# A change to a kernel

A Trainium2 kernel in Tile for eight cores. Each change is traced through the code before it is run; then its result is given, and at the end why.

## The inputs

From the reference program:

~~~python
D_MODEL = 1024
BATCH = 1
SEQ = 512
DEPTH = 1
N_HEADS = 8
N_KV = 2
GQ = N_HEADS // N_KV
HD = 64
Q_WIDTH = N_HEADS * HD
KV_WIDTH = N_KV * HD
WINDOW = 128
BLK = 128
N_FGROUPS = 4
FG_DIM = 128
F_WIDTH = N_FGROUPS * FG_DIM
N_BUCKETS = 32
MAX_DIST = 128
D_FF = 2816
EPS = 1e-6
NEG = -1e30
IN_WIDTH = Q_WIDTH + 2 * KV_WIDTH + F_WIDTH + 2 * D_MODEL
kernel_name = "hybrid_window_gqa_fnet_gated_macaron"
_drawn_inputs = setup_float32
def setup_float32(seed: int = 0) -> dict:
    key = jax.random.key(0)
    ks = jax.random.split(key, 20)
    f32 = jnp.float32
    def w(k, shape, fan_in):
        return jax.random.normal(k, shape, f32) * (fan_in ** -0.5)
    def gain(k, shape):
        return 1.0 + 0.02 * jax.random.normal(k, shape, f32)
    return {
        "x": jax.random.normal(ks[0], (BATCH, SEQ, D_MODEL), f32),
        "g_ffn1": gain(ks[1], (DEPTH, D_MODEL)),
        "w_up1": w(ks[2], (DEPTH, D_MODEL, 2 * D_FF), D_MODEL),
        "w_down1": w(ks[3], (DEPTH, D_FF, D_MODEL), D_FF),
        "g_mix": gain(ks[4], (DEPTH, D_MODEL)),
        "w_in": w(ks[5], (DEPTH, D_MODEL, IN_WIDTH), D_MODEL),
        "b_gate": 0.01 * jax.random.normal(ks[6], (DEPTH, 2 * D_MODEL), f32),
        "sink": 0.5 * jax.random.normal(ks[7], (DEPTH, N_HEADS), f32),
        "rel_bias": 0.5 * jax.random.normal(ks[8], (N_BUCKETS, N_HEADS), f32),
        "w_branch_a": w(ks[9], (DEPTH, Q_WIDTH, D_MODEL), Q_WIDTH),
        "w_branch_b": w(ks[10], (DEPTH, F_WIDTH, D_MODEL), F_WIDTH),
        "w_out": w(ks[11], (DEPTH, D_MODEL, D_MODEL), D_MODEL),
        "g_ffn2": gain(ks[12], (DEPTH, D_MODEL)),
        "w_up2": w(ks[13], (DEPTH, D_MODEL, 2 * D_FF), D_MODEL),
        "w_down2": w(ks[14], (DEPTH, D_FF, D_MODEL), D_FF),
        "g_final": gain(ks[15], (D_MODEL,)),
    }
def setup_float32(seed=0):
    import zlib
    import numpy as np
    out = dict(_drawn_inputs(seed))
    spreads = {}
    factors = {'g_ffn1': 6.11,
     'g_mix': 7.208,
     'b_gate': 64.0,
     'sink': 8.0,
     'g_ffn2': 7.717,
     'g_final': 8.168}
    for name, (base, spread) in spreads.items():
        noise = np.random.default_rng([zlib.crc32(name.encode()), seed]).standard_normal(out[name].shape)
        drawn = base * np.exp(spread * noise) if base else spread * noise
        out[name] = __import__('jax').numpy.asarray(drawn.astype(out[name].dtype))
    for name, factor in factors.items():
        out[name] = (out[name] * factor).astype(out[name].dtype)
    return out
def setup_inputs():
    return {k: jnp.asarray(v).astype(jnp.bfloat16) for k, v in setup_float32(0).items()}
~~~

## The kernel

This version passes the check below.

~~~python
import numpy as np
import ml_dtypes
import concourse.bass as bass
import concourse.tile as tile
from concourse import mybir
BF = mybir.dt.bfloat16
F32 = mybir.dt.float32
F16 = mybir.dt.float16
I32 = mybir.dt.int32
MAGIC = float(0x5F204000)
RS_R1, RS_B, RS_C0, RS_C3 = 2.0172807434242364, -1.3375883791519332, 1.765450589203098, -0.6877953664671215
ACT = mybir.ActivationFunctionType
ALU = mybir.AluOpType
AX = mybir.AxisListType
ENG = mybir.EngineType
ALL = ("core_a", "core_b", "hbm")
EPS = 1e-6
HID = 352
UPW = 2 * HID
ACTN = {(0, 1), (-1, 0), (-1, 1), (-1, 2), (-1, 3), (0, 2), (0, 3), (1, 0), (1, 1), (1, 2), (1, 3), (2, 1), (2, 2)}
def input_shard_spec():
    return {
        "w_down1": (None, ALL, None),
        "w_down2": (None, ALL, None),
        "w_branch_a": (None, None, ALL),
        "w_branch_b": (None, None, ALL),
        "w_out": (None, ALL, None),
    }
def _constants():
    p = np.arange(128)
    ident = np.eye(128)
    ones = np.full((128, 128), 1.0 / 1024)
    sel = (p[:, None] % 16 == np.arange(16)[None, :]).astype(np.float64)
    ang = 2 * np.pi * np.outer(p, p) / 128
    one = np.ones((128, 64))
    epsr = np.zeros((128, 128))
    epsr[0] = np.float32(EPS).astype(ml_dtypes.bfloat16).astype(np.float64)
    epsr[1] = EPS - epsr[0]
    cst = np.concatenate([ident, ones, 0.5 * sel, epsr, one, np.cos(ang), np.sin(ang), ident[::-1]], axis=1)
    s = np.arange(512)
    k1 = np.arange(257)
    a1 = 2 * np.pi * (np.outer(s, k1) % 512) / 512
    dft = np.concatenate([np.cos(a1), np.sin(a1)], axis=1) / 256.0
    dft = dft.reshape(4, 128, 514).transpose(1, 0, 2).reshape(128, 2056)
    rel = np.arange(512) - 255
    n = np.abs(rel)
    half, max_exact = 16, 8
    n_safe = np.maximum(n, 1).astype(np.float32)
    large = max_exact + (np.log(n_safe / max_exact) / np.log(128 / max_exact) * (half - max_exact)).astype(np.int32)
    large = np.minimum(large, half - 1)
    bucket = (rel > 0).astype(np.int32) * half + np.where(n < max_exact, n, large)
    onehot = np.zeros((33, 512))
    for i in range(512):
        if n[i] <= 128:
            onehot[bucket[i], i] = 1.0
        else:
            onehot[32, i] = -1e30
    bf = lambda a: np.ascontiguousarray(a.astype(np.float32)).astype(ml_dtypes.bfloat16)
    return bf(cst), bf(dft), bf(onehot)
def kernel(tc, ins, outs):
    nc = tc.nc
    out = outs[0]
    cst_np, dft_np, oh_np = _constants()
    cst_d = nc.inline_tensor(cst_np, name="cst_tab")
    dft_d = nc.inline_tensor(dft_np, name="dft_tab")
    oh_d = nc.inline_tensor(oh_np, name="oh_tab")
    sync, act, dve, pe, pool = nc.sync, nc.scalar, nc.vector, nc.tensor, nc.gpsimd
    pid = sync.partition_id()
    from contextlib import ExitStack
    with ExitStack() as es:
        sb = es.enter_context(tc.sbuf_pool(name="sb", bufs=1))
        wk = es.enter_context(tc.sbuf_pool(name="wk", bufs=2))
        dr = es.enter_context(tc.tile_pool(name="dr", bufs=1, space=bass.MemoryType.DRAM))
        psA = es.enter_context(tc.psum_pool(name="psA", bufs=4))
        psD = es.enter_context(tc.psum_pool(name="psD", bufs=2))
        psS = es.enter_context(tc.psum_pool(name="psS", bufs=2))
        def mm_tile():
            return psA.tile([128, 512], F32, name="mm")
        def dn_tile():
            return psD.tile([128, 512], F32, name="dn")
        def sm_tile():
            return psS.tile([128, 512], F32, name="sm")
        xloc = sb.tile([64, 1024], BF, name="xloc")
        cst = sb.tile([128, 464], BF, name="cst")
        trg = sb.tile([128, 384], BF, name="trg")
        ident, ones = cst[:, 0:128], cst[:, 128:256]
        sel50, epsr, one = cst[:, 256:272], cst[0:2, 272:400], cst[0:2, 400:464]
        cosd, sind = trg[:, 0:128], trg[:, 128:256]
        g1b = sb.tile([8, 128], BF, name="g1b")
        gb = sb.tile([24, 128], BF, name="gb")
        gbg = sb.tile([2, 128], BF, name="gbg")
        wu = [sb.tile([128, 8 * UPW], BF, name=f"wu{l}") for l in range(2)]
        wd = [sb.tile([128, 3, 1024], BF, name=f"wd{l}") for l in range(2)]
        wqk = sb.tile([128, 8, 128], BF, name="wqk")
        wvf = sb.tile([128, 8, 128], BF, name="wvf")
        wg = sb.tile([128, 2, 8, 128], BF, name="wg")
        wba = sb.tile([128, 8, 128], BF, name="wba")
        wbb = sb.tile([128, 4, 128], BF, name="wbb")
        wo = sb.tile([128, 1024], BF, name="wo")
        dft = sb.tile([128, 4, 514], BF, name="dft")
        oh = sb.tile([33, 512], BF, name="oh")
        rb = sb.tile([33, 1], BF, name="rb")
        skb = sb.tile([1, 1], BF, name="skb")
        scr = dr.tile([1, 512], BF, name="scr")
        bias = sb.tile([128, 384], BF, name="bias")
        brev = sb.tile([128, 384], BF, name="brev")
        w_in = ins["w_in"][0]
        def UPIECE(l, k, i, gated=False):
            v = wu[l][:].rearrange("p (c f) -> p c f", c=8)
            src = ins["w_up1" if l == 0 else "w_up2"][0].rearrange("(c p) (k f) -> p c k f", p=128, k=2)
            if k == 2:
                if gated:
                    gate(v[0:1, 0, 352:353])
                sync.dma_start(out=v[:, :, 352:384], in_=src[:, :, 1, bass.ds(pid * HID + 320, 32)])
                return
            sl = slice(4 * i, 4 * i + 4)
            o, n = (384, 320) if k else (0, 352)
            if gated:
                gate(v[0:1, 4 * i, o : o + 1])
            sync.dma_start(out=v[:, sl, o : o + n], in_=src[:, sl, k, bass.ds(pid * HID, n)])
        def load_down(l, w):
            sync.dma_start(out=wd[l][:, 0:2, :], in_=w[0, 0:256].rearrange("(c p) f -> p c f", p=128))
            sync.dma_start(out=wd[l][0:96, 2, :], in_=w[0, 256:352])
        def load_in(dst, start, n):
            sync.dma_start(out=dst, in_=w_in[:, bass.ds(start, n)].rearrange("(c p) f -> p c f", p=128))
        def gate(t):
            dve.memset(t, 0.0)
        act.dma_start(out=cst[:], in_=cst_d[:, 0:464])
        act.dma_start(out=g1b[:], in_=ins["g_ffn1"][0].rearrange("(c p) -> c p", p=128))
        xr = ins["x"][0].rearrange("(j r) d -> j r d", j=4)
        sync.dma_start(out=xloc[:], in_=xr[:, bass.ds(pid * 16, 16), :])
        UPIECE(0, 0, 0)
        UPIECE(0, 0, 1)
        UPIECE(0, 1, 0)
        def SMALL():
            for i, g in enumerate(("g_mix", "g_ffn2", "g_final")):
                src = ins[g][0] if len(ins[g].shape) == 2 else ins[g][:]
                sync.dma_start(out=gb[8 * i : 8 * i + 8, :], in_=src.rearrange("(c p) -> c p", p=128))
            bg = ins["b_gate"][0].rearrange("(k r p) -> k r p", k=2, p=128)
            sync.dma_start(out=gbg[:], in_=bg[:, bass.ds(pid, 1), :].rearrange("k r p -> (k r) p"))
            sync.dma_start(out=rb[0:32, :], in_=ins["rel_bias"][:, bass.ds(pid, 1)])
            sync.dma_start(out=skb[:], in_=ins["sink"][:, bass.ds(pid, 1)])
            sync.dma_start(out=oh[:], in_=oh_d[:, :])
        def LOADS1():
            gate(wd[0][0:1, 0, 0:1])
            load_down(0, ins["w_down1"])
            sync.dma_start(out=trg[:], in_=cst_d[:, 464:848])
            sync.dma_start(out=wbb[:], in_=ins["w_branch_b"][0].rearrange("(c p) f -> p c f", p=128))
            SMALL()
            load_in(wqk[:, :, 0:64], pid * 64, 64)
            load_in(wqk[:, :, 64:128], (pid // 4) * 64 + 512, 64)
            load_in(wvf[:, :, 0:64], (pid // 4) * 64 + 640, 64)
            load_in(wvf[:, :, 64:128], pid * 64 + 768, 64)
            for h in range(2):
                sync.dma_start(out=dft[:, 2 * h : 2 * h + 2].rearrange("p c k -> p (c k)"), in_=dft_d[:, 1028 * h : 1028 * h + 1028])
        def GPIECE(k, h):
            gate(wg[0:1, k, 4 * h, 0:1])
            start = pid * 128 + (1280 + 1024 * k)
            src = w_in[:, bass.ds(start, 128)].rearrange("(c p) f -> p c f", p=128)
            sync.dma_start(out=wg[:, k, 4 * h : 4 * h + 4], in_=src[:, 4 * h : 4 * h + 4])
        def APIECE():
            gate(wba[0:1, 0, 0:1])
            for h in range(2):
                sync.dma_start(out=wba[64 * h : 64 * h + 64], in_=ins["w_branch_a"][0].rearrange("(c p) f -> p c f", p=64))
        def OPIECE():
            gate(wo[0:1, 0:1])
            sync.dma_start(out=wo[:], in_=ins["w_out"][0])
        def WPIECE(h):
            w = ins["w_down2"]
            gate(wd[1][0:1, h, 0:1])
            n = 96 if h == 2 else 128
            sync.dma_start(out=wd[1][0:n, h, :], in_=w[0, h * 128 : h * 128 + n])
        hsrc = [[sb.tile([128, 128], F16, name=f"hs{s}{j}") for j in range(4)] for s in range(3)]
        hall = [[sb.tile([128, 8, 8, 16], F16, name=f"ha{s}{j}") for j in range(4)] for s in range(3)]
        rc = [[sb.tile([128, 1024], BF, name=f"rc{s}{j}") for j in range(4)] for s in range(3)]
        rt = sb.tile([128, 257], BF, name="rt")
        rtall = sb.tile([128, 8, 257], BF, name="rtall")
        ot = [sb.tile([128, 128], BF, name=f"ot{n}") for n in range(4)]
        otall = [sb.tile([128, 8, 128], BF, name=f"oa{n}") for n in range(4)]
        yall = [sb.tile([128, 1024], BF, name=f"yall{j}") for j in range(4)]
        shared = [t[:] for s in range(3) for t in hall[s] + rc[s]] + [rtall[:]] + [t[64 * (n % 2) : 64 * (n % 2) + 64] for n, t in enumerate(otall)] + [t[:] for t in yall]
        cc = es.enter_context(tc.collective(replica_groups=[list(range(8))], shared_outs=shared, sems=40))
        semi = iter(cc.sems)
        def gather(dst, src, pat, dst_ap=None):
            s = next(semi)
            dst_ap = dst[:] if dst_ap is None else dst_ap
            n = cc.remote_dma_broadcast_einops(dst_ap, src, remote_sem=s, repeat=pat)
            cc.wait_inc(s, n, acquire=[dst_ap])
        def gatherh(dst, src):
            gather(dst, src[:], "R p f -> S p R f", dst_ap=dst[:].rearrange("p r c q -> p r (c q)"))
        def scatter(dst, src):
            s = next(semi)
            n = cc.remote_dma_broadcast_einops(dst[:], src[:], remote_sem=s, rearrange="R (S q) f -> S (R q) f")
            cc.wait_inc(s, n, acquire=[dst[:]])
        es.enter_context(tc.manual_schedule(engines={ENG.PE, ENG.Activation, ENG.DVE, ENG.Pool, ENG.SP}))
        gT = sb.tile([128, 34], F32, name="gT")
        xT = sb.tile([128, 8, 64], F32, name="xT")
        dve.memset(rb[32:33, :], 1.0)
        warm = sb.tile([128, 512], BF, name="warm")
        dve.memset(warm[:], 0.0)
        zr = sb.tile([128, 32], BF, name="zr")
        zx = sb.tile([64, 32], BF, name="zx")
        ssel = sb.tile([128, 4, 32], F32, name="ssel")
        gfin = sb.tile([128, 256], BF, name="gfin")
        yTs = [sb.tile([128, 8, 32], BF, name=f"yT{j}") for j in range(3)]
        for zt in [zr[:], zx[32:64, :], ssel[:], gfin[:]] + [t[:] for t in yTs]:
            dve.memset(zt, 0.0)
        dum = sb.tile([1, 2], F32, name="dum")
        dve.memset(dum[:], 1.0)
        def rsq(m, n, nm):
            r = wk.tile([128, n], F32, name=nm)
            act.activation(r[:], m, ACT.Abs_reciprocal_sqrt, scale=RS_C3 * RS_C3)
            return r
        def RSQLOAD():
            act.activation(dum[:, 1:2], dum[:, 0:1], ACT.Abs_reciprocal_sqrt)
        def SILULOAD():
            act.activation(dum[:, 1:2], dum[:, 0:1], ACT.Silu)
        def EXPLOAD():
            act.activation(dum[:, 1:2], dum[:, 0:1], ACT.Exp)
        def rsqrt(m, n, nm):
            y = wk.tile([128, n], F32, name=nm + "y")
            t = wk.tile([128, n], F32, name=nm + "t")
            q = wk.tile([128, n], F32, name=nm + "q")
            dve.tensor_scalar(y[:].bitcast(I32), m.bitcast(I32), -0.5, MAGIC, op0=ALU.mult, op1=ALU.add)
            dve.tensor_tensor(t[:], y[:], y[:], op=ALU.mult)
            dve.tensor_tensor(t[:], t[:], m, op=ALU.mult)
            dve.scalar_tensor_tensor(q[:], t[:], RS_B, t[:], op0=ALU.add, op1=ALU.mult)
            dve.scalar_tensor_tensor(y[:], t[:], RS_R1, y[:], op0=ALU.subtract, op1=ALU.mult)
            dve.scalar_tensor_tensor(y[:], q[:], RS_C0, y[:], op0=ALU.add, op1=ALU.mult)
            return y
        def warmup(n, w=512):
            junk = sm_tile()
            for _ in range(n):
                pe.matmul(junk[:, 0:w], lhsT=warm[:, 0:128], rhs=warm[:, 0:w], start=True, stop=True)
        RSQLOAD()
        warmup(6)
        t = sm_tile()
        pe.matmul(t[:, 0:8], lhsT=g1b[:], rhs=ident[0:8, 0:8], start=True, stop=True)
        act.activation(gT[:, 0:8], t[:, 0:8], ACT.Copy, scale=RS_C3)
        x0 = sm_tile()
        for c in range(8):
            pe.matmul(x0[:, c * 16 : c * 16 + 16], lhsT=xloc[0:16, c * 128 : c * 128 + 128], rhs=ident[0:16, 0:16], start=True, stop=True)
        x0v = x0[:, 0:128].rearrange("p (c t) -> p c t", c=8)
        sq00 = sb.tile([128, 8, 16], BF, name="sq00")
        act.activation(sq00[:], x0v, ACT.Square)
        xp = mm_tile()
        for c in range(8):
            pe.matmul(xp[:, c * 64 : c * 64 + 64], lhsT=xloc[:, c * 128 : c * 128 + 128], rhs=ident[0:64, 0:64], start=True, stop=True)
        xpv = xp[:].rearrange("p (c t) -> p c t", c=8)
        ss0 = sm_tile()
        pe.matmul(ss0[:, 0:16], lhsT=epsr, rhs=one[:, 0:16], start=True, stop=False)
        for c in range(8):
            pe.matmul(ss0[:, 0:16], lhsT=ones, rhs=sq00[:, c, :], start=False, stop=(c == 7))
        rs0 = rsq(ss0[:, 0:16], 16, "rn")
        sq0 = sb.tile([128, 8, 64], BF, name="sq0")
        act.activation(sq0[:], xpv, ACT.Square)
        g8 = gT[:, 0:8].unsqueeze(2)
        gx00 = sb.tile([128, 8, 16], F32, name="gx00")
        dve.tensor_tensor(gx00[:], x0v, g8.to_broadcast([128, 8, 16]), op=ALU.mult)
        def hmul(dst, gx, rsb, s, j):
            if (s, j) in ACTN:
                dve.scalar_tensor_tensor(dst, gx, -1.0, rsb, op0=ALU.mult, op1=ALU.mult)
            else:
                dve.tensor_tensor(dst, gx, rsb, op=ALU.mult)
        def hput(j, gx, rs):
            hmul(hsrc[0][j][:].rearrange("p (c q) -> p c q", c=8), gx, rs.unsqueeze(1).to_broadcast([128, 8, 16]), -1, j)
            gatherh(hall[0][j], hsrc[0][j])
        hput(0, gx00[:], rs0[:])
        UPIECE(0, 2, 0, gated=True)
        UPIECE(0, 1, 1, gated=True)
        ssp = sm_tile()
        pe.matmul(ssp[:, 0:64], lhsT=epsr, rhs=one, start=True, stop=False)
        for c in range(8):
            pe.matmul(ssp[:, 0:64], lhsT=ones, rhs=sq0[:, c, :], start=False, stop=(c == 7))
        rsr = rsq(ssp[:, 0:64], 64, "r0")
        act.activation(xT[:], xpv, ACT.Copy)
        SILULOAD()
        gx0 = sb.tile([128, 8, 64], F32, name="gx0")
        dve.tensor_tensor(gx0[:], xpv, g8.to_broadcast([128, 8, 64]), op=ALU.mult)
        warmup(4)
        for j in range(1, 4):
            hput(j, gx0[:, :, 16 * j : 16 * j + 16], rsr[:, 16 * j : 16 * j + 16])
        LOADS1()
        xres = [[xT[:, :, 16 * j : 16 * j + 16] for j in range(4)]]
        for s in range(3):
            xres.append([sb.tile([128, 8, 16], F32, name=f"xr{s}{j}")[:] for j in range(4)])
        hid = {}
        gu = {}
        def UPG(l, j, hs):
            ha = hall[0 if l == 0 else 2][j]
            if 0 in hs:
                gu["t", l, j] = mm_tile()
            t = gu["t", l, j]
            for h in hs:
                for c in range(8):
                    o = c * UPW + h * 128
                    pe.matmul(t[:, h * 128 : h * 128 + 128], lhsT=wu[l][:, o : o + 128], rhs=ha[:, :, c, :], start=(c == 0), stop=(c == 7))
        def UPA(l, j):
            UPG(l, j, (0, 1, 2))
            UPT(l, j)
        def UPT(l, j):
            ha = hall[0 if l == 0 else 2][j]
            w = wu[l]
            t = gu["t", l, j]
            for c in range(8):
                for i in range(2):
                    o = c * UPW + 640
                    pe.matmul(t[64 * i : 64 * i + 64, 384:448], lhsT=w[:, o : o + 64], rhs=ha[:, 4 * i : 4 * i + 4, c, :], start=(c == 0), stop=(c == 7))
            a = wk.tile([128, 448], F32, name="ag")
            hd = wk.tile([128, 3, 128], BF, name="hd")
            act.activation(a[:, 0:256], t[:, 0:256], ACT.Silu)
            act.activation(a[96:128, 320:448], t[64:96, 256:384], ACT.Silu)
            for i in range(2):
                act.activation(a[64 * i : 64 * i + 64, 256:320], t[0:64, 256 + 64 * i : 320 + 64 * i], ACT.Silu)
            dve.tensor_tensor(hd[64:96, 2, :], a[96:128, 320:448], t[96:128, 256:384], op=ALU.mult)
            for i in range(2):
                p = slice(64 * i, 64 * i + 64)
                dve.tensor_tensor(hd[0:64, 2, p], a[p, 256:320], t[p, 384:448], op=ALU.mult)
            gu[l, j] = a
            hid[l, j] = hd
        def UPB(l, j):
            ha = hall[0 if l == 0 else 2][j]
            u = mm_tile()
            for h in range(2):
                for c in range(8):
                    o = c * UPW + 384 + h * 128
                    pe.matmul(u[:, h * 128 : h * 128 + 128], lhsT=wu[l][:, o : o + 128], rhs=ha[:, :, c, :], start=(c == 0), stop=(c == 7))
            dve.tensor_tensor(hid[l, j][:, 0:2].rearrange("p h t -> p (h t)"), gu[l, j][:, 0:256], u[:, 0:256], op=ALU.mult)
        def evac_rs(s, j, tiles):
            pd = wk.tile([128, 1024], BF, name="pd")
            if s == 1 and j == 1:
                act.activation(pd[:, 0:512], tiles[0][:], ACT.Copy)
            else:
                dve.tensor_copy(pd[:, 0:512], tiles[0][:])
            act.activation(pd[:, 512:1024], tiles[1][:], ACT.Copy)
            scatter(rc[s][j], pd)
        def DOWN(l, j):
            hd = hid[l, j]
            tiles = []
            for half in range(2):
                t = dn_tile()
                for h in range(3):
                    k = 96 if h == 2 else 128
                    pe.matmul(t[:], lhsT=hd[0:k, h, :], rhs=wd[l][0:k, h, half * 512 : half * 512 + 512], start=(h == 0), stop=(h == 2))
                tiles.append(t)
            evac_rs(0 if l == 0 else 2, j, tiles)
        st = {}
        def SUM(s, j):
            t = sm_tile()
            for c in range(8):
                pe.matmul(t[:, c * 16 : c * 16 + 16], lhsT=rc[s][j][:, c * 128 : c * 128 + 128], rhs=sel50, start=True, stop=True)
            x1 = xres[s + 1][j]
            dve.tensor_tensor(x1, t[:, 0:128].rearrange("p (c q) -> p c q", c=8), xres[s][j], op=ALU.add)
            sq = wk.tile([128, 128], BF, name="sq")
            act.activation(sq[:].rearrange("p (c q) -> p c q", c=8), x1, ACT.Square)
            gx = wk.tile([128, 8, 16], F32, name="gx")
            gcol = gT[:, 8 * (s + 1) : 8 * (s + 1) + 8]
            dve.tensor_tensor(gx[:], x1, gcol.unsqueeze(2).to_broadcast([128, 8, 16]), op=ALU.mult)
            st[s, j] = (sq, gx)
        def NORMA(s, j):
            sq, gx = st[s, j]
            t = sm_tile()
            pe.matmul(t[:, 0:16], lhsT=epsr, rhs=one[:, 0:16], start=True, stop=False)
            for c in range(8):
                pe.matmul(t[:, 0:16], lhsT=ones, rhs=sq[:, c * 16 : c * 16 + 16], start=False, stop=(c == 7))
            st["r", s, j] = (rsq if (s, j) in ACTN else rsqrt)(t[:, 0:16], 16, "rn")
        def NORMB(s, j):
            rs, gx = st["r", s, j], st[s, j][1]
            rsb = rs[:].unsqueeze(1).to_broadcast([128, 8, 16])
            if s < 2:
                hmul(hsrc[s + 1][j][:].rearrange("p (c q) -> p c q", c=8), gx[:], rsb, s, j)
                gatherh(hall[s + 1][j], hsrc[s + 1][j])
            else:
                yT = yTs[j]
                hmul(yT[:, :, 0:16], gx[:], rsb, s, j)
                st["y", j] = yT
        def NORM(s, j):
            NORMA(s, j)
            NORMB(s, j)
        def TOKTAB():
            dve.tensor_copy(zr[:, 0:16], sel50)
            dve.tensor_copy(zx[32:64, 0:16], ident[32:64, 48:64])
            gf = ins["g_final"][:]
            for g in range(4):
                dve.tensor_scalar(ssel[:, g, 0:16], sel50, 1.0 / 512, None, op0=ALU.mult)
                sync.dma_start(out=gfin[32 * g : 32 * g + 16, :], in_=bass.AP(gf.tensor, gf.offset + 256 * g, [[0, 16], [1, 256]]))
        def DOWNL(l=1):
            hd = hid[l, 3]
            pd = wk.tile([128, 1024], BF, name="pd")
            for a, n, t in ((0, 512, dn_tile()), (512, 256, dn_tile()), (768, 256, mm_tile())):
                for h in range(3):
                    k = 96 if h == 2 else 128
                    pe.matmul(t[:, 0:n], lhsT=hd[0:k, h, :], rhs=wd[l][0:k, h, a : a + n], start=(h == 0), stop=(h == 2))
                if a == 512:
                    act.activation(pd[:, a : a + n], t[:, 0:n], ACT.Copy)
                else:
                    dve.tensor_copy(pd[:, a : a + n], t[:, 0:n])
                if a != 512:
                    sl = slice(0, 512) if a == 0 else slice(512, 1024)
                    scatter(rc[2 * l][3][:, sl], pd[:, sl])
        def TOK(k):
            if k == 0:
                at["tok"] = mm_tile()
            t = at["tok"]
            src, z, r = (xloc, zx, slice(32, 64)) if k == 0 else (rc[k - 1][3], zr, slice(0, 128))
            for g in range(4):
                pe.matmul(t[32 * g : 32 * g + 32, 0:256], lhsT=z[r], rhs=src[r, 256 * g : 256 * g + 256], start=(k == 0), stop=(k == 3))
        def put(j, y):
            sm, n = next(semi), 0
            for g in range(4):
                n += cc.remote_dma_broadcast_einops(yall[j][:, 256 * g : 256 * g + 256], y[32 * g : 32 * g + 16, :], remote_sem=sm, repeat="R q f -> S (R q) f")
            cc.wait_inc(sm, n, acquire=[yall[j][:]])
            sync.dma_start(out=out[0, 128 * j : 128 * j + 128, :], in_=yall[j][:])
        def TOKN():
            t = at["tok"][:, 0:256]
            jk = sb.tile([128, 256], BF, name="tokj")
            ssq = sb.tile([128, 1], F32, name="tokss")
            act.activation(jk[:], t, ACT.Square, accum_out=ssq[:])
            m = sm_tile()
            pe.matmul(m[:, 0:1], lhsT=epsr, rhs=one[:, 0:1], start=True, stop=False)
            pe.matmul(m[:, 0:1], lhsT=ssel[:].rearrange("p g q -> p (g q)"), rhs=ssq[:], start=False, stop=True)
            ri = sb.tile([128, 1], F32, name="tokri")
            act.activation(ri[:], m[:, 0:1], ACT.Abs_reciprocal_sqrt)
            y = sb.tile([128, 256], BF, name="toky")
            dve.scalar_tensor_tensor(y[:], t, ri[:], gfin[:], op0=ALU.mult, op1=ALU.mult)
            put(3, y)
        def FIN(j):
            yT = st["y", j]
            yq = wk.tile([128, 256], BF, name="yq")
            t = dn_tile()
            for i in range(2):
                for g in range(4):
                    pe.matmul(t[32 * g : 32 * g + 32, 128 * i : 128 * i + 128], lhsT=yT[:, 2 * g + i, :], rhs=ident, start=True, stop=True)
            dve.tensor_copy(yq[:], t[:, 0:256])
            put(j, yq)
        qT = sb.tile([64, 512], F16, name="qT")
        kT = sb.tile([64, 512], F16, name="kT")
        vf = sb.tile([128, 4, 128], BF, name="vf")
        at = {}
        ga = sb.tile([128, 2, 512], F32, name="ga")
        def ev(e, dst, src, scale=1.0):
            if e == "a":
                act.activation(dst, src, ACT.Copy, scale=scale)
            elif scale == 1.0:
                dve.tensor_copy(dst, src)
            else:
                dve.tensor_scalar(dst, src, scale, None, op0=ALU.mult)
        def zmm(j, w):
            ha = hall[1][j]
            t = mm_tile()
            for c in range(8):
                pe.matmul(t[:, 0:128], lhsT=w[:, c, :], rhs=ha[:, :, c, :], start=(c == 0), stop=(c == 7))
            return t
        def ZQ(j, e="d"):
            t = zmm(j, wqk)
            sl = slice(128 * j, 128 * j + 128)
            ev(e, kT[:, sl], t[64:128, 0:128])
            ev(e, qT[:, sl], t[0:64, 0:128], 0.125)
        def ZF(j, e="a"):
            t = zmm(j, wvf)
            vt = wk.tile([128, 128], BF, name="vft")
            ev(e, vt[:], t[:, 0:128])
            at["vt", j] = vt
        def ZV(j, e="a"):
            t = sm_tile()
            pe.matmul(t[:, 0:128], lhsT=at["vt", j][:], rhs=ident, start=True, stop=True)
            ev(e, vf[:, j, :], t[:, 0:128])
        def ZG(j, k, raw=False):
            t = zmm(j, wg[:, k])
            dst = ga[:, k, 128 * j : 128 * j + 128]
            if raw:
                dve.tensor_copy(dst, t[:, 0:128])
            else:
                act.activation(dst, t[:, 0:128], ACT.Tanh, bias=gT[:, 32 + k : 33 + k], scale=0.5)
        def ZT(j, ks=(0, 1)):
            for k in ks:
                dst = ga[:, k, 128 * j : 128 * j + 128]
                act.activation(dst, dst, ACT.Tanh, bias=gT[:, 32 + k : 33 + k], scale=0.5)
        scs = [sb.tile([128, 385], F32, name=f"sc{n}") for n in range(4)]
        pps = [sb.tile([128, 385], BF, name=f"pp{n}") for n in range(4)]
        dgs = [sb.tile([128, 128], BF, name=f"dg{n}") for n in range(4)]
        pts = [sb.tile([128, 384], BF, name=f"pt{n}") for n in range(4)]
        dens = sb.tile([128, 4], F32, name="dens")
        def rng(n):
            lo, hi = max(n - 1, 0), min(n + 2, 4)
            return lo, hi, (hi - lo) * 128, (lo - (n - 1)) * 128
        def SCA(n):
            lo, hi, w, b0 = rng(n)
            t = mm_tile()
            pe.matmul(t[:, 0:w], lhsT=qT[:, n * 128 : n * 128 + 128], rhs=kT[:, lo * 128 : hi * 128], start=True, stop=True)
            sc = scs[n]
            mx = sb.tile([128, 1], F32, name=f"mx{n}")
            dve.tensor_tensor_reduce(sc[:, 1 : 1 + w], t[:, 0:w], bias[:, b0 : b0 + w], scale=1.0, scalar=sc[:, 0:1], op0=ALU.add, op1=ALU.max, accum_out=mx[:])
            nm = sb.tile([128, 1], F32, name=f"nm{n}")
            dve.tensor_scalar(nm[:], mx[:], -1.0, None, op0=ALU.mult)
            at["nm", n] = nm
        def SCB(n):
            lo, hi, w, b0 = rng(n)
            act.activation(pps[n][:, 0 : 1 + w], scs[n][:, 0 : 1 + w], ACT.Exp, bias=at["nm", n][:], accum_out=dens[:, n : n + 1])
        def SC2(n):
            rd = wk.tile([128, 1], F32, name="rd")
            dve.reciprocal(rd[:], dens[:, n : n + 1])
            dve.tensor_scalar(dgs[n][:], ident, rd[:], None, op0=ALU.mult)
        def PVT(n, e="a"):
            lo, hi, w, b0 = rng(n)
            t = mm_tile()
            for i in range(hi - lo):
                pe.matmul(t[:, i * 128 : i * 128 + 128], lhsT=pps[n][:, 1 + i * 128 : 129 + i * 128], rhs=dgs[n][:], start=True, stop=True)
            ev(e, pts[n][:, 0:w], t[:, 0:w])
        def PVM(n):
            lo, hi, w, b0 = rng(n)
            t = sm_tile()
            p = slice(64 * (n % 2), 64 * (n % 2) + 64)
            for i in range(hi - lo):
                pe.matmul(t[p, 0:128], lhsT=vf[:, lo + i, 0:64], rhs=pts[n][:, i * 128 : i * 128 + 128], start=(i == 0), stop=(i == hi - lo - 1))
            dve.tensor_copy(ot[n][p], t[p, 0:128])
            gather(otall[n], ot[n][p], "R d t -> S d R t", dst_ap=otall[n][p])
        one1 = sb.tile([1, 128], BF, name="one1")
        dve.memset(one1[:], 1.0)
        def TABLES():
            t = sm_tile()
            pe.matmul(t[:, 0:24], lhsT=gb[0:24, :], rhs=ident[0:24, 0:24], start=True, stop=True)
            pe.matmul(t[:, 24:26], lhsT=gbg[:], rhs=ident[0:2, 0:2], start=True, stop=True)
            pe.matmul(t[:, 26:27], lhsT=one1[:], rhs=skb[:], start=True, stop=True)
            b = mm_tile()
            pe.matmul(b[0:1, :], lhsT=rb[:], rhs=oh[:], start=True, stop=True)
            dve.tensor_scalar(gT[:, 8:32], t[:, 0:24], RS_C3, None, op0=ALU.mult)
            dve.tensor_scalar(gT[:, 32:34], t[:, 24:26], 0.5, None, op0=ALU.mult)
            for n in range(4):
                dve.tensor_copy(scs[n][:, 0:1], t[:, 26:27])
            bt = sb.tile([1, 512], BF, name="bt")
            act.activation(bt[:], b[0:1, :], ACT.Copy)
            sync.dma_start(out=scr[:], in_=bt[:])
            flat = scr[:].rearrange("a b -> (a b)")
            toep = bass.AP(flat.tensor, flat.offset, [[1, 128], [1, 384]])
            sync.dma_start(out=brev[:], in_=toep)
        def BIAS():
            t = mm_tile()
            pe.matmul(t[:, 0:384], lhsT=trg[:, 256:384], rhs=brev[:], start=True, stop=True)
            act.activation(bias[:], t[:, 0:384], ACT.Copy)
        wcs = sb.tile([128, 8, 128], BF, name="wcs")
        wcn = sb.tile([128, 8, 128], BF, name="wcn")
        sgn = sb.tile([128, 1], F32, name="sgn")
        pool.memset(sgn[0:64], 1.0)
        pool.memset(sgn[64:128], -1.0)
        def WFOLD():
            for h in range(2):
                t = mm_tile()
                for r in range(4):
                    for k, m in ((0, cosd), (1, sind)):
                        pe.matmul(
                            t[64 * k : 64 * k + 64, r * 128 : r * 128 + 128],
                            lhsT=m[:, (r % 2) * 64 : (r % 2) * 64 + 64],
                            rhs=wbb[:, 2 * h + r // 2, :],
                            start=True,
                            stop=True,
                        )
                act.activation(wcs[:, 4 * h : 4 * h + 4].rearrange("p g f -> p (g f)"), t[:], ACT.Copy)
            pool.tensor_scalar(wcn[:], wcs[:], sgn[:, 0:1], None, op0=ALU.mult)
        def RD(j):
            if j == 0:
                at["rd"] = dn_tile()
            t = at["rd"]
            for h in range(2):
                pe.matmul(t[64 * h : 64 * h + 64, 0:257], lhsT=vf[:, j, 64:128], rhs=dft[:, j, 257 * h : 257 * h + 257], start=(j == 0), stop=(j == 3))
            if j == 3:
                dve.tensor_copy(rt[:], t[:, 0:257])
                gather(rtall, rt[:], "R d t -> S d R t")
        def YB(h):
            t = at["yb", h] = mm_tile()
            w = wcs if h else wcn
            for r in range(8):
                pe.matmul(t[:, 0:256], lhsT=w[:, r, :], rhs=rtall[:, r, h : 256 + h], start=(r == 0), stop=(r == 7))
        def YM(h):
            sl = slice(256 * h, 256 * h + 256)
            t = at["yb", h]
            y = t[:, 255::-1] if h else t[:, 0:256]
            dve.scalar_tensor_tensor(m2[:, sl], ga[:, 1, sl], 1.0, y, op0=ALU.add, op1=ALU.mult)
        m2 = sb.tile([128, 512], BF, name="m2")
        m1 = sb.tile([128, 512], BF, name="m1")
        mx = sb.tile([128, 512], BF, name="mx")
        def BA(h):
            tt = [dn_tile(), dn_tile()]
            for q in range(8):
                for i in range(2):
                    p = slice(64 * i, 64 * i + 64)
                    pe.matmul(tt[i][:, 0:128], lhsT=wba[p, q, :], rhs=otall[2 * h + i][p, q, :], start=(q == 0), stop=(q == 7))
            for i in range(2):
                sl = slice(256 * h + 128 * i, 256 * h + 128 * i + 128)
                dve.scalar_tensor_tensor(m1[:, sl], ga[:, 0, sl], 1.0, tt[i][:, 0:128], op0=ALU.add, op1=ALU.mult)
                dve.tensor_tensor(mx[:, sl], m1[:, sl], m2[:, sl], op=ALU.add)
        def WO(j):
            tiles = []
            for half in range(2):
                t = mm_tile()
                pe.matmul(t[:], lhsT=mx[:, 128 * j : 128 * j + 128], rhs=wo[:, half * 512 : half * 512 + 512], start=True, stop=True)
                tiles.append(t)
            evac_rs(1, j, tiles)
        def W(n=1):
            junk = dn_tile()
            for _ in range(n):
                pe.matmul(junk[:, 0:512], lhsT=warm[:, 0:128], rhs=warm[:, 0:512], start=True, stop=True)
        UPA(0, 0)
        UPB(0, 0)
        UPA(0, 1)
        UPB(0, 1)
        DOWN(0, 0)
        UPA(0, 2)
        WFOLD()
        GPIECE(0, 0)
        GPIECE(0, 1)
        UPIECE(1, 0, 0, True)
        TABLES()
        UPB(0, 2)
        SUM(0, 0)
        DOWN(0, 1)
        NORM(0, 0)
        GPIECE(1, 0)
        UPA(0, 3)
        GPIECE(1, 1)
        UPIECE(1, 0, 1, True)
        DOWN(0, 2)
        SUM(0, 1)
        UPB(0, 3)
        RSQLOAD()
        NORM(0, 1)
        BIAS()
        DOWNL(0)
        ZQ(0)
        SUM(0, 2)
        ZF(0)
        ZG(0, 0, True)
        NORMA(0, 2)
        NORMB(0, 2)
        SUM(0, 3)
        ZQ(1)
        ZF(1)
        NORMA(0, 3)
        EXPLOAD()
        NORMB(0, 3)
        APIECE()
        OPIECE()
        UPIECE(1, 1, 0, True)
        UPIECE(1, 1, 1, True)
        UPIECE(1, 2, 0, True)
        SCA(0)
        SCB(0)
        ZV(0)
        ZQ(2)
        ZF(2)
        ZV(1)
        SCA(1)
        SCB(1)
        ZQ(3)
        SC2(0)
        ZF(3)
        ZV(2)
        SC2(1)
        SCA(2)
        SCA(3)
        ZG(1, 0)
        ZV(3)
        SCB(2)
        SCB(3)
        RD(0)
        RD(1)
        RD(2)
        RD(3)
        PVT(0)
        PVT(1)
        SC2(2)
        SC2(3)
        ZG(0, 1)
        PVT(2, "d")
        PVM(0)
        PVT(3)
        PVM(1)
        ZG(1, 1)
        PVM(3)
        PVM(2)
        WPIECE(0)
        WPIECE(1)
        WPIECE(2)
        ZT(0, (0, ))
        ZG(2, 0)
        ZG(2, 1)
        ZG(3, 0)
        ZG(3, 1)
        YB(0)
        YM(0)
        BA(0)
        RSQLOAD()
        YB(1)
        WO(0)
        YM(1)
        BA(1)
        WO(1)
        WO(2)
        WO(3)
        W(2)
        SUM(1, 0)
        W(1)
        SUM(1, 1)
        NORM(1, 0)
        W(1)
        SUM(1, 2)
        NORM(1, 1)
        W(1)
        SUM(1, 3)
        NORM(1, 2)
        UPG(1, 0, (0, 1))
        NORM(1, 3)
        SILULOAD()
        UPG(1, 0, (2, ))
        UPT(1, 0)
        UPB(1, 0)
        UPA(1, 1)
        UPB(1, 1)
        TOKTAB()
        DOWN(1, 0)
        UPA(1, 2)
        UPB(1, 2)
        SUM(2, 0)
        DOWN(1, 1)
        NORM(2, 0)
        UPA(1, 3)
        RSQLOAD()
        FIN(0)
        SUM(2, 1)
        UPB(1, 3)
        NORMA(2, 1)
        DOWN(1, 2)
        NORMB(2, 1)
        DOWNL()
        FIN(1)
        TOK(0)
        SUM(2, 2)
        TOK(1)
        NORMA(2, 2)
        TOK(2)
        NORMB(2, 2)
        TOK(3)
        FIN(2)
        TOKN()
~~~

## The check

Each version is built for the chip and then run in the instruction-level simulator with its race detector on. The run must end, and the outputs must be finite and agree with the reference within bounds. A version can fail by a data race, a semaphore race, a deadlock, NaN or inf, wrong values, a read of memory that it has not written, or a refusal by the build. The simulator fills memory that was never written with NaN and refuses most reads of bytes that still belong to an earlier tile. Tile gives a tile its slot at its first write; tiles of one tag take their slots in the order in which the code first writes them, while other ready work may be reordered; a deadlock over slots is found when the kernel is built.

## Change 1, to the kernel above

~~~diff
--- before.py
+++ after.py
@@ -17,7 +17,7 @@
 EPS = 1e-6
 HID = 352
 UPW = 2 * HID
-ACTN = {(0, 1), (-1, 0), (-1, 1), (-1, 2), (-1, 3), (0, 2), (0, 3), (1, 0), (1, 1), (1, 2), (1, 3), (2, 1), (2, 2)}
+ACTN = {(0, 1), (-1, 0), (-1, 1), (-1, 2), (-1, 3), (0, 2), (0, 3), (2, 1), (2, 2)}
 def input_shard_spec():
     return {
         "w_down1": (None, ALL, None),
@@ -539,10 +539,6 @@
             pe.matmul(t[:, 0:384], lhsT=trg[:, 256:384], rhs=brev[:], start=True, stop=True)
             act.activation(bias[:], t[:, 0:384], ACT.Copy)
         wcs = sb.tile([128, 8, 128], BF, name="wcs")
-        wcn = sb.tile([128, 8, 128], BF, name="wcn")
-        sgn = sb.tile([128, 1], F32, name="sgn")
-        pool.memset(sgn[0:64], 1.0)
-        pool.memset(sgn[64:128], -1.0)
         def WFOLD():
             for h in range(2):
                 t = mm_tile()
@@ -556,7 +552,6 @@
                             stop=True,
                         )
                 act.activation(wcs[:, 4 * h : 4 * h + 4].rearrange("p g f -> p (g f)"), t[:], ACT.Copy)
-            pool.tensor_scalar(wcn[:], wcs[:], sgn[:, 0:1], None, op0=ALU.mult)
         def RD(j):
             if j == 0:
                 at["rd"] = dn_tile()
@@ -566,16 +561,24 @@
             if j == 3:
                 dve.tensor_copy(rt[:], t[:, 0:257])
                 gather(rtall, rt[:], "R d t -> S d R t")
-        def YB(h):
-            t = at["yb", h] = mm_tile()
-            w = wcs if h else wcn
+        yq = sb.tile([128, 257], F32, name="yqs")
+        def YB():
+            ty = [mm_tile(), mm_tile()]
             for r in range(8):
-                pe.matmul(t[:, 0:256], lhsT=w[:, r, :], rhs=rtall[:, r, h : 256 + h], start=(r == 0), stop=(r == 7))
+                for h in range(2):
+                    p = slice(64 * h, 64 * h + 64)
+                    pe.matmul(ty[h][:, 0:257], lhsT=wcs[p, r, :], rhs=rtall[p, r, :], start=(r == 0), stop=(r == 7))
+            act.activation(yq[:], ty[1][:, 0:257], ACT.Copy)
+            at["yb"] = ty[0]
         def YM(h):
             sl = slice(256 * h, 256 * h + 256)
-            t = at["yb", h]
-            y = t[:, 255::-1] if h else t[:, 0:256]
-            dve.scalar_tensor_tensor(m2[:, sl], ga[:, 1, sl], 1.0, y, op0=ALU.add, op1=ALU.mult)
+            t = at["yb"]
+            yb = sb.tile([128, 256], F32, name=f"yb{h}")
+            if h:
+                dve.tensor_tensor(yb[:], t[:, 256:0:-1], yq[:, 256:0:-1], op=ALU.add)
+            else:
+                dve.tensor_tensor(yb[:], t[:, 0:256], yq[:, 0:256], op=ALU.subtract)
+            dve.scalar_tensor_tensor(m2[:, sl], ga[:, 1, sl], 1.0, yb[:], op0=ALU.add, op1=ALU.mult)
         m2 = sb.tile([128, 512], BF, name="m2")
         m1 = sb.tile([128, 512], BF, name="m1")
         mx = sb.tile([128, 512], BF, name="mx")
@@ -585,6 +588,9 @@
                 for i in range(2):
                     p = slice(64 * i, 64 * i + 64)
                     pe.matmul(tt[i][:, 0:128], lhsT=wba[p, q, :], rhs=otall[2 * h + i][p, q, :], start=(q == 0), stop=(q == 7))
+            at["ba", h] = tt
+        def BM(h):
+            tt = at["ba", h]
             for i in range(2):
                 sl = slice(256 * h + 128 * i, 256 * h + 128 * i + 128)
                 dve.scalar_tensor_tensor(m1[:, sl], ga[:, 0, sl], 1.0, tt[i][:, 0:128], op0=ALU.add, op1=ALU.mult)
@@ -678,42 +684,40 @@
         ZG(1, 1)
         PVM(3)
         PVM(2)
+        ZT(0, (0, ))
+        YB()
+        BA(0)
+        YM(0)
+        BM(0)
+        ZG(2, 0)
+        WO(0)
+        ZG(2, 1)
+        WO(1)
+        ZG(3, 0)
+        ZG(3, 1)
+        YM(1)
+        SILULOAD()
+        BA(1)
+        BM(1)
+        SUM(1, 0)
+        WO(2)
+        WO(3)
+        NORM(1, 0)
+        W(2)
+        SUM(1, 1)
+        NORM(1, 1)
+        W(2)
         WPIECE(0)
         WPIECE(1)
         WPIECE(2)
-        ZT(0, (0, ))
-        ZG(2, 0)
-        ZG(2, 1)
-        ZG(3, 0)
-        ZG(3, 1)
-        YB(0)
-        YM(0)
-        BA(0)
-        RSQLOAD()
-        YB(1)
-        WO(0)
-        YM(1)
-        BA(1)
-        WO(1)
-        WO(2)
-        WO(3)
-        W(2)
-        SUM(1, 0)
-        W(1)
-        SUM(1, 1)
-        NORM(1, 0)
-        W(1)
+        UPA(1, 0)
         SUM(1, 2)
-        NORM(1, 1)
-        W(1)
+        NORMA(1, 2)
+        UPB(1, 0)
+        NORMB(1, 2)
         SUM(1, 3)
-        NORM(1, 2)
-        UPG(1, 0, (0, 1))
-        NORM(1, 3)
-        SILULOAD()
-        UPG(1, 0, (2, ))
-        UPT(1, 0)
-        UPB(1, 0)
+        NORMA(1, 3)
+        NORMB(1, 3)
         UPA(1, 1)
         UPB(1, 1)
         TOKTAB()
~~~

### Trace

1. Hunks in order.
 - `ACTN` loses (1,0) to (1,3), which changes the engine and sign path of NORMA/NORMB for s=1.
 - `wcn`, `sgn`, two `pool.memset` calls and the `pool.tensor_scalar` are removed.
 - `yq` (tag `yqs`, [128,257] F32) is added. `YB()` now takes two `mm` tiles and uses K=64 halves. `YM` adds tiles `yb0` and `yb1`.
 - `BA` is split into `BA` (matmuls into two `dn` tiles) and `BM` (DVE).
 - The calls are reordered: WPIECE goes later, YB earlier, WO is interleaved with ZG, SUM(1,0) comes before WO(2), UPA(1,0) comes before SUM(1,2), and one RSQLOAD goes.

2. `ACTN`. Do the two sites stay in step? `NORMA` picks `(rsq if (s, j) in ACTN else rsqrt)`. `NORMB` calls `hmul(..., s, j)`, which tests the same pair. For s=1 both now take the else branch.
 - Sign: `gT[:, 8:32]` is scaled by RS_C3, about -0.688. `rsq` returns 1/(|C3|·sqrt(m)), so it needs the -1.0 factor. `rsqrt` builds its result with the polynomial whose leading constant is divided out, and needs no minus.
 - Check of `rsqrt` with t = y²m = 1: q = (1-1.33759)·1 = -0.33759. Then y·(1-2.01728) = -1.01728y, and times (q+1.76545 = 1.42786) gives -1.45254y. Now 1/C3 = -1.45391, so the product with gT is 0.99906 at that seed point, of the correct sign and near 1. The pair (0,0) already needs this path, so the scale is the intended one.

3. `rsqrt` tiles: tags `rny`, `rnt`, `rnq`, two slots each. The longest holding is NORMA(1,2), UPB(1,0), NORMB(1,2), with no other `rsqrt` between. Is the bitcast of `m` legal? It is a 4-byte view of an `sm` tile that the matmul wrote. DVE takes one PSUM tensor input in that instruction and one in `t*m`. Closed.

4. Pool removal. Who still reads `wcn` or `sgn`? Only old `YB` and `WFOLD` did, and both reads are gone. No explicit wait was attached to them.

5. Algebra of YB.
 - Old h=0: the sum over 128 partitions of `wcn`·`rtall[:, r, 0:256]`, where rows 64..127 are negated, so C - S at k=0..255.
 - New: `ty[0]` holds C over partitions 0..63 and `ty[1]` holds S over 64..127, both for k=0..256. `yb0 = t[:, 0:256] - yq[:, 0:256]` is C - S.
 - Old h=1: `wcs` over `rtall[:, r, 1:257]`, read with `255::-1`, so C + S for k=256 down to 1. New: `256:0:-1` starts at 256 and ends at 1, 256 elements, with the sum. The same values result, without a bf16 rounding of y because `yq` and `yb` are F32.

6. Is the interleaving of two accumulation groups safe? For r=0 the order is h=0 start, h=1 start; for r=4 neither flag is set; for r=7 both stop. The Trainium skill's PSUM page warns that a first matmul clears the has_written bits of its whole bank in the quadrants it writes, and that different row tiles must not write one bank at the same time. `ty = [mm_tile(), mm_tile()]` gives two live [128,512] F32 tiles, 2048 bytes each, so two banks. Output width 257 ≤ 512. Operands `wcs[p]` and `rtall[p]` start at the same partition, 0 or 64.

7. First writers. `wcs` is filled by WFOLD for g 0..7 on both 64-row halves (k=0 and k=1). `rtall` comes from RD(3)'s gather, which covers all 128 partitions and 257 columns. `yq[:]` is fully written by ACT before YM reads columns 0..256. FIN's own `yq` is local and tagged `yq` in `wk`, so it collides with neither the closure name nor the tag `yqs`.

8. Operand legality in YM. `tensor_tensor` has one PSUM input (`t`) and one SBUF input. The following `scalar_tensor_tensor` reads `ga` and `yb`, both SBUF starting at partition 0, so one quadrant. Negative steps were already in use on PSUM. On SBUF, `256:0:-1` stays within the 257 columns.

9. Slots of `mm`, four of them. `ty[0]` lives from YB to YM(1). First writes after it: ty1, ZG(2,0), WO(0) two, ZG(2,1), WO(1) two, ZG(3,0), ZG(3,1). Can a tile here need ty0's slot?
 - YM(1) needs `ga[:, 1, 256:512]`, thus ZG(2,1) and ZG(3,1) on PE. If slots went round in fixed order, WO(0)'s second tile would wait for ty0 and a cycle would form.
 - Tile takes slots from a free pool. With ty0 kept, three slots remain.
 - By hand: ty0 s0, ty1 s1, ZG(2,0) s2, WO(0) first s3. WO(0) second takes s1, freed by the ACT copy to `yq`, which is earlier in ACT's order. ZG(2,1) takes s2 after the tanh. WO(1) takes s3 and s1 after WO(0)'s DVE and ACT copies. ZG(3,0) takes s2, and ZG(3,1) takes a slot freed by WO(1)'s ACT evacuation.
 - None of these releases needs YM(1). Closed by the free pool, and this is the riskiest place.

10. `dn`, two slots. BA(0) takes both and BM(0) releases them. BA(1) takes both and BM(1) releases them. The next `dn` is W(2) after NORM(1,0). BM(0) is ahead of everything in DVE order that needs BA(1). No cycle.

11. Data readiness after the reorder.
 - YM(0) and BM(0) need gates for tokens 0..255: ZG(0,0) with ZT(0), ZG(1,0), ZG(0,1), ZG(1,1), all earlier.
 - WO(0) and WO(1) read `mx` columns 0..255, written by BM(0). BM(1) writes 256..511 after ZG(2,0), ZG(3,0) and YM(1). WO(2) and WO(3) follow it.
 - BA reads `otall` 0..3, gathered by the four PVM calls before.

12. SUM(1,0) before WO(2): PE and DVE stall for `rc[1][0]`. Its senders are all cores' WO(0), which precedes SUM(1,0) in the same program on every core. UPA(1,0) needs every core's NORM(1,0), also earlier. No cross-core circle. `next(semi)` is called the same number of times: 14 scatters, 12 gatherh, 4 PVM, 1 `rtall`, 4 `put` = 35 of 40, each semaphore used by one transfer set.

13. WPIECE sits after NORM(1,1), before UPA(1,0). Its first reader is DOWN(1,0), later. Its gate is a DVE memset before the load on the same bytes, so Tile orders the DMA. `wd[1]` has no earlier reader.

14. Work tiles: `sq`/`gx` hold at most one outstanding pair per step now. `hd` and `ag`: UPA(1,0) and UPA(1,1) hold two, then DOWN(1,0) frees one before UPA(1,2). `pd`: the four WO calls rotate over two slots, freed by the scatter of the earlier one.

15. ACT tables: SILULOAD now comes before Square, Copy and Silu. Removing the RSQLOAD costs nothing, since s=1 uses DVE; the later RSQLOAD still precedes FIN(0). The Trainium skill says the back end places a load before each activation that needs one, so this is timing only.

16. Weighing. No fault survived. The arithmetic is equivalent, new operands are legal, and every new read follows its writer. The riskiest new access is `at["yb"]` held across seven further `mm` tiles after ty1; it closes because slots come from a free pool and each earlier tile is released by evacuations not behind YM(1). The version is forecast to pass, with remaining doubt on that slot assignment.

Verdict before the run: it passes the check (chance of passing: 84 in 100).

### Result

The version passed the check.

## Why change 1 passed

A near version read memory that it had not written, or went out of bounds:

~~~text
concourse.bass_interp.WorkerFailure: Worker process crashed during simulation: 1 (exit code 1), 2 (exit code 1), 5 (exit code 1), 6 (exit code 1), 7 (exit code 1), 8 (exit code 1)
Worker 1 raised RuntimeError: Attempt to read data for sbuf tensor ga_335 (id: 109) accessed memory that's partially uninitialized
(The other workers' errors are in this exception's `raised`, and on stderr.)
~~~

From that version to this one:

~~~diff
--- before.py
+++ after.py
@@ -695,6 +695,6 @@
         WO(1)
         ZG(3, 0)
+        ZG(3, 1)
         YM(1)
-        ZG(3, 1)
         SILULOAD()
         BA(1)
~~~

The place that could most easily have broken is the read of `ga` in YM(1). With h=1 the slice is 256 to 511, so `dve.scalar_tensor_tensor(m2[:, sl], ga[:, 1, sl], 1.0, yb[:], ...)` needs the tanh gates of tokens 256 to 383 from ZG(2, 1) and of tokens 384 to 511 from ZG(3, 1). `ga` is allocated once and nothing else writes those columns of plane 1.

In this version `ZG(3, 1)` stands directly before `YM(1)`, so the read depends on its `act.activation(dst, ..., ACT.Tanh, ...)`. The near version called `YM(1)` first. Tile tracks dependencies from the accesses already traced, so a writer issued later orders nothing before the read. The message reports `ga_335` as "partially uninitialized". It names the tensor but not the instruction; YM(1) is the reader, since the diff moves `ZG(3, 1)` across that call alone, and one half of its slice was written while the other was not. BM(1) reads plane 0, whose last writer `ZG(3, 0)` precedes it in both versions.

The deciding rule comes from the message and from the order of calls: for most reads, a tile's bytes must be written by an earlier call than the one that reads them.

The other risk, `at["yb"]` held across the later `mm` tiles, built and ran: no deadlock over slots was found.

On a chip. No chip run of this version is shown, and a pass in the simulator leaves that open.

The trace in hindsight. The forecast was right. Step 9 holds the deciding fact, that YM(1) needs "ZG(2,1) and ZG(3,1)", but uses it only for slots; step 11 lists the gates for YM(0) and BM(0) and never closes YM(1)'s read against its writers.

One count in step 16 is false: "seven further `mm` tiles after ty1" should be eight: ZG(2,0), two of WO(0), ZG(2,1), two of WO(1), ZG(3,0), ZG(3,1). Step 2 is slightly off: "1/C3 = -1.45391" is -1.45392, and "0.99906" is 0.99905. Step 14 is right for `hd` only: DOWN does not read `ag`, whose last reader is UPB, so UPB(1,0) and not DOWN(1,0) frees that slot.

The result settles the doubt over slot assignment in step 9, which rested on slots coming from a free pool.

To carry over. When calls that fill slices of one tile are reordered around a call that reads several of those slices at once, list the columns read and check that the writer of each stands earlier in the code.
